# A change to a kernel

A Trainium2 kernel in raw Bass. Each change is traced through the code before it is run; then its result is given, and at the end why.

## The inputs

From the reference program:

~~~python
D_MODEL = 1024
BATCH = 1
SEQ = 256
DEPTH = 1
GRID_W = 64
CTX_LEN = 256
HEAD_DIM = 64
N_Q_HEADS = 8
N_KV_HEADS = 2
Q_GROUP = N_Q_HEADS // N_KV_HEADS
ATT_Q_W = N_Q_HEADS * HEAD_DIM
ATT_KV_W = N_KV_HEADS * HEAD_DIM
Q_BLOCK = 128
ROPE_THETA = 10000.0
ROPE_AXIS_DIM = HEAD_DIM // 2
HY_W = D_MODEL // 4
HY_ORDER = 2
HY_SHORT = 3
HY_BANDS = 16
HY_EMB = 2 * HY_BANDS + 1
HY_FFN = 64
HY_DECAY_TARGET = 1e-2
HY_DECAY_SHORT_PCT = 0.3
HY_DECAY_LONG_PCT = 1.5
FN_GROUPS = 4
FN_GROUP_W = D_MODEL // 16
FN_W = FN_GROUPS * FN_GROUP_W
MIX_W = ATT_Q_W + HY_W + FN_W
N_BRANCH = 3
OFF_Q = 0
OFF_K = OFF_Q + ATT_Q_W
OFF_V = OFF_K + ATT_KV_W
OFF_HY = OFF_V + ATT_KV_W
OFF_FN = OFF_HY + (HY_ORDER + 1) * HY_W
OFF_GATE = OFF_FN + FN_W
IN_W = OFF_GATE + N_BRANCH * D_MODEL
N_EXPERTS = 16
EXPERT_FF = 2 * D_MODEL
CAPACITY_FACTOR = 2
EPS = 1e-6
DEPTH_2 = 2
RWKV_WIDTH = D_MODEL // 4
RWKV_HEADS = RWKV_WIDTH // HEAD_DIM
RWKV_DECAY_LORA = 64
RWKV_ICLR_LORA = 64
MLA_V = 64
def setup_inputs(seed=0):
    out = dict(first_inputs(seed))
    for name, value in second_inputs(seed + 1).items():
        if name != "x":
            out[name + "_2"] = value
    return out
def setup_inputs(seed=0):
    import zlib
    import numpy as np
    out = dict(_drawn_inputs(seed))
    spreads = {}
    factors = {'ctx': 3.986,
     'norm1_g': 5.975,
     'norm2_g': 6.934,
     'q_gain': 8.0,
     'k_gain': 8.0,
     'hy_short_b': 7.852,
     'hy_f_b1': 6.227,
     'hy_f_b2': 5.088,
     'hy_f_freq': 8.0,
     'rwkv_w_up_2': 8.0,
     'rwkv_a_up_2': 3.103,
     'rwkv_k_k_2': 5.522,
     'rwkv_k_a_2': 5.595,
     'rwkv_ln_g_2': 8.0,
     'rwkv_ln_b_2': 8.0,
     'mla_q_norm_g_2': 8.0,
     'mla_kv_norm_g_2': 8.0,
     'ret_gn_g_2': 7.663}
    for name, (base, spread) in spreads.items():
        noise = np.random.default_rng([zlib.crc32(name.encode()), seed]).standard_normal(out[name].shape)
        drawn = base * np.exp(spread * noise) if base else spread * noise
        out[name] = jnp.asarray(drawn.astype(out[name].dtype))
    for name, factor in factors.items():
        out[name] = (out[name] * factor).astype(out[name].dtype)
    return out
~~~

## The kernel

This version passes the check below. Parts that the changes do not touch are left out, as marked.

~~~python
from contextlib import ExitStack
import numpy as np
import concourse.bass as bass
from concourse import mybir
P = 128
D = 1024
KD = D // P
T = 256
NT = T // P
HEAD = 64
E = 16
CAP = 2 * T // E
# ... lines 13 to 28 left out
MUL, ADD, SUB, MAX = ALU.mult, ALU.add, ALU.subtract, ALU.max
def shape_tables():
# ... lines 31 to 107 left out
    out["tri"] = np.stack([s_ < t_, s_ > t_, s_ <= t_, s_ > t_], 1)
# ... lines 109 to 111 left out
    out["slots"] = np.broadcast_to(np.arange(1, CAP + 1), (P, CAP))
# ... lines 113 to 115 left out
PACKS = dict(
    mixer_consts=dict(tri=(4, P), level_fwd=(8, P), level_bwd=(8, P), ahead=(NT, T), behind=(NT, T),
# ... lines 118 to 123 left out
    at, out = 0, {}
# ... lines 125 to 162 left out
    at, out = 0, {}
# ... lines 164 to 167 left out
def host_layout(i):
    def pad(a):
        return np.concatenate([a, np.zeros((P - a.shape[0],) + a.shape[1:], a.dtype)], 0)
    rows = lambda a: a.reshape(-1, P, a.shape[-1]).transpose(1, 0, 2).reshape(P, -1)
# ... lines 172 to 188 left out
    o["small1"] = np.concatenate([pad(i["hy_f_w1"][0]), pad(i["hy_f_w2"][0]), pad(i["hy_f_w3"][0]),
                                  rows(i["w_router"][0])], 1)
    o["positions"] = np.broadcast_to(i["positions_2"].reshape(1, T), (P, T))
# ... lines 192 to 199 left out
    tiles = np.concatenate([wi[..., :kpe], wi[..., kpe + 32:], wi[..., kpe:kpe + 32], gap,
                            np.zeros(wi.shape[:2] + (P,), wi.dtype)], 2).reshape(*wi.shape[:2], 24, P)
    o["w_in_2"] = panels(tiles[:, :, [j for pair in IN_PAIRS for j in pair]].reshape(*wi.shape[:2], -1), 16)
    o["w_out_2"] = panels(i["w_out_2"], 16)
    o["vec2"] = np.stack([np.concatenate([
# ... lines 205 to 208 left out
        np.broadcast_to(i["ret_log_rate_2"][l].reshape(1, 8), (P, 8))], 1) for l in range(2)])
    o["small2"] = np.stack([np.concatenate([
        i["rwkv_w_up_2"][l].reshape(P, 256), i["rwkv_a_up_2"][l].reshape(P, 256), i["rwkv_g_up_2"][l],
        rows(i["mla_w_uq_2"][l]), rows(i["mla_w_ukv_2"][l])], 1) for l in range(2)])
# ... lines 213 to 236 left out
class Arena:
    def __init__(self, ring, cols):
        self.ring, self.at, self.cols = ring, 0, cols
    def take(self, *dims, rows=P):
# ... lines 241 to 243 left out
        a = self.ring[0:rows, self.at:self.at + n]
# ... lines 245 to 257 left out
def attention(nc, c, ps, ar, q_of, k_of, v_of, out_of, n_heads, n_keys):
    kt = n_keys // P
    with Stage(nc, "attention") as st:
# ... lines 261 to 265 left out
        scored, lowest, exped, inverted, scaled, turned, copied, mixed, stored = (st.sem(n) for n in (
            "scored", "lowest", "exped", "inverted", "scaled", "turned", "copied", "mixed", "stored"))
        units = [(h, t) for h in range(n_heads) for t in range(NT)]
        with st.block() as block:
            @block.tensor
            def _(pe):
                def scores(u):
                    h, t = units[u]
                    if u >= 4:
                        pe.wait_ge(exped, u - 3)
                    pe.matmul(ps[u % 4][:, 0:n_keys], q_of(h, t), k_of(h), start=True, stop=True).then_inc(scored, 1)
                def turn(u):
                    pe.wait_ge(scaled, u + 1)
                    if u >= 2:
                        pe.wait_ge(copied, u - 1)
# ... lines 281 to 284 left out
                def mix(h):
                    pe.wait_ge(copied, 2 * h + 2)
                    if h >= 2:
                        pe.wait_ge(stored, h - 1)
# ... lines 289 to 301 left out
            def _(ve):
                def head(u):
                    ve.wait_ge(scored, u + 1)
                    if u >= 4:
                        ve.wait_ge(exped, u - 3)
                    ve.tensor_reduce(low[:, u % 4:u % 4 + 1], ps[u % 4][:, 0:n_keys], AX.X, MAX,
                                     negate=True).then_inc(lowest, 1)
                def tail(u):
                    ve.wait_ge(exped, u + 1)
# ... lines 311 to 320 left out
            def _(sc):
                def turn_out(u):
# ... lines 323 to 326 left out
                    sc.activation(probT[:, h % 2, :, t * P:(t + 1) * P],
                                  ps[4 + u % 2][:, 0:n_keys].rearrange("p (j n) -> p j n", n=P),
                                  ACT.Copy).then_inc(copied, 1)
                def store(h):
                    sc.wait_ge(mixed, h + 1)
                    o = out_of(h)
                    sc.activation(o[1], ps[6 + h % 2][o[0]:o[0] + HEAD, 0:T], ACT.Copy).then_inc(stored, 1)
                for u in range(len(units) + 6):
                    if u < len(units):
# ... lines 336 to 338 left out
                        sc.activation(prob[:, u % 4], ps[u % 4][:, 0:n_keys], ACT.Exp, bias=low[:, u % 4:u % 4 + 1],
                                      accum_out=tot[:, u % 4:u % 4 + 1]).then_inc(exped, 1)
# ... lines 341 to 355 left out
class LongConv:
    def __init__(self, sems, c, ps, bufs, cst, spec, n, z, bias, gate, out):
        self.c, self.ps, self.cst, self.n, self.z, self.bias, self.gate, self.out = c, ps, cst, n, z, bias, gate, out
        self.turned, self.copied, self.transformed, self.products, self.mixed, self.inverse, self.gated = sems
# ... lines 360 to 367 left out
    def pe_transform(self, pe):
        pe.wait_ge(self.copied, self.n + 1)
# ... lines 370 to 382 left out
    def dve_copy(self, ve):
        ve.wait_ge(self.turned, self.n + 1)
        ve.tensor_copy(self.zt, self.ps[0].rearrange("p (a b) -> p a b", b=T)).then_inc(self.copied, 1)
    def dve_mix(self, ve):
        f1, f2, s, bank = self.f1, self.f2, self.spec, lambda f: self.ps[1 + f][:, 0:T]
# ... lines 388 to 406 left out
        self.cst, self.positions, self.tables = cst, positions, tables
# ... lines 408 to 435 left out
def project_in(nc, c, ps, ring, extra, I, cst, tables, xT, hT, vec, cond, mod, gain, proj, kv, spare, in_slots, in_loaded,
               consts_here):
    with Stage(nc, "project_in") as st:
# ... lines 439 to 446 left out
        rows = st.sb("rows", [P, 2 * P])
# ... lines 448 to 452 left out
        slots, turns, first, tiles = 6, 3, 2, 4
# ... lines 454 to 456 left out
        with st.block() as block:
# ... lines 458 to 473 left out
            def _(pe):
# ... lines 475 to 482 left out
                def turn(n):
# ... lines 484 to 486 left out
                    for j in range(2):
                        mm = pe.transpose(ps[7][:, j * P:(j + 1) * P], rows[:, j * P:(j + 1) * P], c["ident"])
# ... lines 489 to 511 left out
            def _(sc):
# ... lines 513 to 515 left out
                def tile_rows(n):
# ... lines 517 to 519 left out
                    sc.activation(rows, ps[5][:, 0:2 * P], ACT.Copy).then_inc(rows_out, 1)
# ... lines 521 to 562 left out
def project_out(nc, c, ps, I, ring, extra, early, late, xT, h, mod, gain, proj, mix, router, expert_slots, expert_loaded,
                final_g, t, cond, kv, spec, ctx_h):
    with Stage(nc, "project_out") as st:
# ... lines 566 to 576 left out
        rows = st.sb("rows", [P, 2 * P])
# ... lines 578 to 584 left out
        with st.block() as block:
            @block.sync
            def _(sp):
                for slot, src, sem in late:
                    sp.dma_start(slot, src).then_inc(sem, 16)
# ... lines 590 to 609 left out
            def _(pe):
# ... lines 611 to 618 left out
                def turn(n):
# ... lines 620 to 622 left out
                    for j in range(2):
                        mm = pe.transpose(ps[7][:, j * P:(j + 1) * P], rows[:, j * P:(j + 1) * P], c["ident"])
# ... lines 625 to 650 left out
            def _(sc):
                for q in range(KD):
                    d.act_added(sc, q, 0, 0)
                    if q in sum_behind:
# ... lines 655 to 657 left out
                        sc.activation(rows, ps[5][:, 0:2 * P], ACT.Copy).then_inc(rows_out, 1)
# ... lines 659 to 704 left out
def prepare_heads(nc, c, ps, ar, cst, vec, q, kv, k_other, v_tok):
# ... lines 706 to 710 left out
    with Stage(nc, "heads") as st:
# ... lines 712 to 714 left out
        with st.block() as block:
# ... lines 716 to 743 left out
            def _(ve):
# ... lines 745 to 750 left out
                for g, w in enumerate((1, 2, 2)):
                    tiles = lambda a: a[:, 0:w * T].rearrange("p (a b) -> p a b", b=T)
                    wide = lambda a: a.unsqueeze(1).broadcast_to([P, w, T])
# ... lines 754 to 760 left out
def hyena_fourier(nc, c, ps, ar, cst, vec, spec, x, fx, hy_out, fn_out, early):
# ... lines 762 to 765 left out
    with Stage(nc, "hyena") as st:
        sems = [st.sem(n) for n in ("turned", "copied", "transformed", "products", "mixed", "inverse", "gated")]
# ... lines 768 to 773 left out
        with st.block() as block:
            @block.sync
            def _(sp):
                for slot, src, sem in early:
                    sp.dma_start(slot, src).then_inc(sem, 16)
# ... lines 779 to 849 left out
def moe(nc, c, ps, cst, hT, place_of, x_sel, slot, slot_loaded, src, xT, gate, pool, w_ff, ff_here, x_gain):
# ... lines 851 to 853 left out
    with Stage(nc, "moe") as st:
# ... lines 855 to 874 left out
        highest, exped, shared, turned, chain, placed, placed_t, numbers_here = (
            st.sem(k) for k in ("highest", "exped", "shared", "turned", "chain", "placed", "placed_t", "numbers_here"))
# ... lines 877 to 886 left out
        with st.block() as block:
            @block.sync
            def _(sp):
                sp.dma_start(numbers, cst["slots"]).then_inc(numbers_here, 16)
                for u in range(6, slots):
                    sp.dma_start(slot[u], src[0, u]).then_inc(slot_loaded[u], 16)
                for r in range(slots, 2 * n):
                    sp.wait_ge(panel_done, r - slots + 1)
                    sp.dma_start(slot[r % slots], src[r // n, r % n]).then_inc(slot_loaded[r % slots], 16)
                sp.dma_start(ff_slot(pool, 0), w_ff[0]).then_inc(ff_here[0], 16)
                with sp.Fori(1, E // 2) as i:
                    for r in range(2 * n):
                        sp.wait_ge(panel_done, i * 2 * n + (r + 1 - slots))
                        sp.dma_start(slot[r % slots], src[i * 2 + r // n, r % n]).then_inc(slot_loaded[r % slots], 16)
# ... lines 901 to 1016 left out
            def _(sc):
# ... lines 1018 to 1030 left out
                for t in range(NT):
                    sc.wait_ge(highest, NT)
                    sc.activation(e1[:, t], ps[t][:, 0:E], ACT.Exp, bias=top[:, t:t + 1],
                                  accum_out=tot[:, t:t + 1]).then_inc(exped, 1)
# ... lines 1035 to 1042 left out
                for t in range(NT):
                    sc.wait_ge(weighted, t + 1)
                    sc.activation(w_tok[:, t, :, 1:4], w_tok[:, t, :, 0:1].broadcast_to([P, E, 3, CAP]), ACT.Copy)\
# ... lines 1046 to 1058 left out
            def _(ve):
# ... lines 1060 to 1080 left out
                ve.wait_ge(exped, NT)
# ... lines 1082 to 1097 left out
                for lo, hi in ((0, head), (head, E)):
                    for t in range(NT):
                        ve.tensor_tensor(sel[:, t, lo:hi], placeT[:, t, lo:hi].unsqueeze(2).broadcast_to([P, hi - lo, CAP]),
                                         numbers.unsqueeze(1).broadcast_to([P, hi - lo, CAP]), ALU.is_equal)\
                            .then_inc(chosen, 1)
                ve.wait_ge(h_turned, 4)
                for t in range(NT):
                    ve.wait_ge(chosen, NT + t + 1)
                    ve.tensor_tensor(w_tok[:, t, :, 0], sel[:, t], aff[:, t].unsqueeze(2).broadcast_to([P, E, CAP]),
# ... lines 1107 to 1132 left out
class Dense:
    def __init__(self, st, c, ring, ps, xT, hT, name, buffers=None, loaded=None, before=0):
        self.c, self.ps, self.xT, self.hT = c, ps, xT, hT
        self.before = before
# ... lines 1137 to 1163 left out
    def act_root(self, sc, m, sums=KD):
        sc.wait_ge(self.summed, sums * (m + 1))
        _, _, bank = self.norm(m)
# ... lines 1167 to 1170 left out
    def act_square_folded(self, sc, m, k):
        if k >= 4:
            sc.wait_ge(self.folded, 6 * m + max(1, k - 4))
        elif m:
# ... lines 1175 to 1182 left out
        _, _, bank = self.norm(m)
# ... lines 1184 to 1190 left out
        _, out, _ = self.norm(m)
# ... lines 1192 to 1195 left out
    def act_norm(self, sc, m, shift, sums=KD):
# ... lines 1197 to 1203 left out
        x, out, _ = self.norm(m)
# ... lines 1205 to 1210 left out
    def dve_lead_shift(self, ve, shift):
        ve.tensor_copy(self.lead[:, :, T:T + 1], shift[:, 0:KD].unsqueeze(2)).then_inc(self.led, 1)
    def dve_lead(self, ve, q, gain):
        ve.tensor_scalar(self.lead[:, q, 0:T], self.xT[:, q], gain[:, q:q + 1], None, MUL).then_inc(self.led, 1)
    def pe_lead(self, pe, w, m, sums, order=range(8)):
# ... lines 1216 to 1224 left out
    def dve_lead_out(self, ve, outs, col):
        for j in range(2):
            bank = self.ps[(0, 7)[j]]
            ve.tensor_copy(col[:, j:j + 1], bank[:, T:T + 1])
            ve.tensor_tensor(outs[j], bank[:, 0:T], self.rstd, MUL).then_inc(self.lead_scaled, 1)
    def pe_lead_pair(self, pe, m, sums, order=range(8)):
# ... lines 1231 to 1233 left out
    def act_lead_gate(self, sc, col):
        sc.wait_ge(self.lead_scaled, 1)
        sc.activation(self.silu[:, 0], self.silu[:, 0], ACT.Silu, bias=col[:, 0:1]).then_inc(self.silu_done, 1)
    def dve_lead_gate(self, ve, hid, col):
        ve.wait_ge(self.panel_done, 1)
        self.dve_lead_out(ve, (self.silu[:, 0], hid[:, 0]), col)
        ve.wait_ge(self.lead_scaled, 2)
        ve.wait_ge(self.silu_done, 1)
        ve.scalar_tensor_tensor(hid[:, 0], hid[:, 0], col[:, 1:2], self.silu[:, 0], ADD, MUL).then_inc(self.bank_free, 1)
# ... lines 1243 to 1282 left out
    def dve_add(self, ve, q, n, gain, norm, m, lead_gain=None):
# ... lines 1284 to 1289 left out
        elif q >= 2:
# ... lines 1291 to 1296 left out
class LayerIn:
    def __init__(self, st, c, l, ring, buffers, ff_here, ps, xT, hT, cond, vec, small, mod, gain, proj, mix, consts, cst,
# ... lines 1299 to 1309 left out
        rows = st.sb("rows", [P, 3, 2 * P])
        acc = consts[:, 0:3 * D].rearrange("p (t n) -> p t n", t=3)
        at = SLOTS * BLK * P
# ... lines 1313 to 1346 left out
        gate_made, gate_out, v_turned, v_copied, halves, exped, q_ready = (
            st.sem(n) for n in ("gate_made", "gate_out", "v_turned", "v_copied", "halves", "exped", "q_ready"))
# ... lines 1349 to 1384 left out
        def turn(pe, n):
# ... lines 1386 to 1388 left out
            for j in range(2):
                mm = pe.transpose(ps[7][:, j * P:(j + 1) * P], rows[:, n % 3, j * P:(j + 1) * P], c["ident"])
# ... lines 1391 to 1505 left out
        def tile_rows(sc, n):
# ... lines 1507 to 1509 left out
            sc.activation(rows[:, n % 3], ps[5][:, 0:2 * P], ACT.Copy).then_inc(rows_out, 1)
        def scalar(sc, beside_last):
# ... lines 1512 to 1575 left out
            for u in range(4):
                for n in range(NT):
                    col = slice(n * P, (n + 1) * P)
                    plus, minus = hb[:, u, n, 0:1], hb[:, u, n, 1:2]
                    sc.activation(b["e1"][:, u, col], cx[:, u, col], ACT.Exp, bias=plus, scale=-rate)
                    sc.activation(b["e2"][:, u, col], cs[:, u, col], ACT.Exp, bias=minus, scale=rate)
                    if u < 2:
                        sc.activation(b["e3"][:, u, col], cs[:, u, col], ACT.Exp, bias=plus, scale=-rate)
            sc.activation(b["ehalf"], hb[:, :, :, 1], ACT.Exp).then_inc(exped, 1)
# ... lines 1585 to 1630 left out
        def vector(ve):
# ... lines 1632 to 1707 left out
            for u in range(4):
                for n in range(NT):
                    col = slice(n * P, (n + 1) * P)
                    m = ve.tensor_tensor_scan(cs[:, u, col], b["sw"][:, u, col], c["zeros"], 0.0, ADD, ADD)
# ... lines 1712 to 1733 left out
            ve.wait_ge(exped, 1)
# ... lines 1735 to 1750 left out
            ve.tensor_copy(b["k"][HEAD:96], ps[7][HEAD:96, 0:T].unsqueeze(1).broadcast_to([32, 8, T]))
            wide = lambda x: x.unsqueeze(1).broadcast_to([96, 2, T])
# ... lines 1753 to 1770 left out
class LayerOut:
    def __init__(self, st, c, l, ring, buffers, ff_here, ps, xT, hT, mod, gain, mix, hid, out_slots, w_ff, after, lead):
# ... lines 1773 to 1775 left out
        col = st.sb("out_col", [P, 2])
# ... lines 1777 to 1820 left out
        def scalar(sc):
# ... lines 1822 to 1827 left out
            d.act_lead_gate(sc, col)
# ... lines 1829 to 1837 left out
        def vector(ve):
# ... lines 1839 to 1846 left out
            d.dve_lead_gate(ve, hid, col)
# ... lines 1848 to 1869 left out
class Store:
    def __init__(self, st, c, ring, buffers, ps, xT, hT, gain, rows, out):
        d = self.d = Dense(st, c, ring, ps, xT, hT, "store", buffers, [])
        gained, turned, by_act, by_dve, stored = (st.sem(n) for n in ("gained", "turned", "by_act", "by_dve", "stored"))
        outs = out.rearrange("(t p) (h d) -> p t h d", p=P, h=2)
        root, rstd = d.root[:, 0:NT], d.root[:, 2:2 + NT]
        bank = lambda t, h: ps[(0, 1, 2, 7)[2 * h + t]]
# ... lines 1877 to 1883 left out
        def sums(pe):
            pe.wait_ge(d.folded, 6)
            pe.wait_ge(d.squared, KD)
            for t in range(NT):
                col = slice(t * P, (t + 1) * P)
                pe.matmul(ps[6][:, t:t + 1], d.rstd[:, col], c["ones"][:, 0:1], start=True, stop=False)
                mm = pe.matmul(ps[6][:, t:t + 1], d.sq[:, 3, col], c["ones"][:, 0:1], start=False, stop=True)
# ... lines 1891 to 1894 left out
        def scalar(sc):
# ... lines 1896 to 1899 left out
            for t in range(NT):
                sc.activation(rows[:, t, 0], bank(t, 0), ACT.Identity, scale=rstd[:, t:t + 1]).then_inc(by_act, 1)
        def vector(ve):
# ... lines 1903 to 1905 left out
            for t in range(NT):
                ve.tensor_scalar(rows[:, t, 1], bank(t, 1), rstd[:, t:t + 1], None, MUL).then_inc(by_dve, 1)
        def sync(sp):
            for t in range(NT):
                sp.wait_ge(by_act, t + 1)
                sp.dma_start(outs[:, t, 0], rows[:, t, 0]).then_inc(stored, 16)
                sp.wait_ge(by_dve, t + 1)
                sp.dma_start(outs[:, t, 1], rows[:, t, 1]).then_inc(stored, 16)
            sp.wait_ge(stored, 64)
        self.sync, self.tensor, self.scalar, self.vector = sync, tensor, scalar, vector
        self.dve_chunk, self.turn = dve_chunk, turn
class Spectrum:
    def __init__(self, st, c, ps, cst, src, vec, spec):
        self.c, self.ps, self.cst, self.src, self.vec, self.spec = c, ps, cst, src, vec, spec
# ... lines 1920 to 1923 left out
        self.masked = st.sb("masked", [P, P])
# ... lines 1925 to 1937 left out
    def sync_first(self, sp):
        sp.dma_start(self.small, self.src).then_inc(self.first_here, 16)
        sp.dma_start(self.feats, self.cst["hy_feats"]).then_inc(self.first_here, 16)
    def sync_later(self, sp):
        for dst, name in ((self.window, "hy_window"), (self.masked, "ones_but_first"), (self.dft, "dft_filter")):
            sp.dma_start(dst, self.cst[name]).then_inc(self.later_here, 16)
# ... lines 1944 to 1958 left out
    def pe_sizes(self, pe):
        pe.wait_ge(self.sized, 1)
        pe.wait_ge(self.later_here, 48)
        for j in range(4):
            mm = pe.matmul(self.ps[0], self.masked if j == 2 else self.c["ones"], self.size[:, j % 2, j // 2],
# ... lines 1964 to 1987 left out
    def dve_window(self, ve):
        ve.wait_ge(self.later_here, 48)
        for t in range(NT):
            for j in range(2):
                ve.wait_ge(self.filtered, 2 * t + j + 1)
                ve.tensor_tensor(self.filt[:, t, j].rearrange("p (o c) -> p o c", o=2),
                                 self.ps[2 + 2 * t + j].rearrange("p (o c) -> p o c", o=2),
                                 self.window[:, t].unsqueeze(1).broadcast_to([P, 2, T]), MUL)\
# ... lines 1996 to 2004 left out
def front(nc, c, ps, ring, extra, I, cst, vec, cond, xT, ctxT, hT, mod, gain, spec, slots, loaded, consts, consts_here):
    v = lambda k: vec[:, V1[k][0]:V1[k][1]]
    n_panels, per_tile, width, tiles = 8, KD // 2, 2 * P, 2
    rows = hT.rearrange("p k n -> p (k n)").rearrange("p (g t d) -> p g t d", g=2, t=NT)
    streams = ((xT, hT[:, :, 0:T]), (ctxT, hT[:, :, T:2 * T]))
    with Stage(nc, "front") as st:
        spectrum = Spectrum(st, c, ps, cst, I["small1"][:, 0:SM1["router"][0]], vec, spec)
        sums = st.sb("sums", [P, width])
# ... lines 2013 to 2016 left out
        ident_here, turned_x, copied, panel_done, sums_out, turned, added = (
            st.sem(k) for k in ("ident_here", "turned_x", "copied", "panel_done", "sums_out", "turned", "added"))
# ... lines 2019 to 2024 left out
        with st.block() as block:
            @block.sync
            def _(sp):
                sp.dma_start(c["ident"], cst["ident"]).then_inc(ident_here, 16)
                for g, src in enumerate((I["x"], I["ctx"])):
                    for t in range(NT):
                        sp.dma_start(rows[:, g, t], src[t * P:(t + 1) * P, :]).then_inc(row_here[2 * g + t], 16)
# ... lines 2032 to 2046 left out
            def _(pe):
# ... lines 2048 to 2067 left out
                for n, (g, t, h) in enumerate(jobs):
                    pe.wait_ge(row_here[2 * g + t], 16)
                    if n >= 4:
                        pe.wait_ge(copied, n - 3)
                    for k in range(4):
                        f = (4 * h + k) * P
                        mm = pe.transpose(ps[2 + n % 4][:, k * P:(k + 1) * P], rows[:, g, t, f:f + P], c["ident"])
# ... lines 2075 to 2097 left out
            def _(sc):
# ... lines 2099 to 2103 left out
                def squares(g):
                    for k in range(KD):
                        sc.wait_ge(copied, 4 * g + 4)
# ... lines 2107 to 2130 left out
            def _(ve):
# ... lines 2132 to 2139 left out
                for n, (g, t, h) in enumerate(jobs):
                    ve.wait_ge(turned_x, n + 1)
                    ve.tensor_copy((xT, ctxT)[g][:, 4 * h:4 * h + 4, t * P:(t + 1) * P],
                                   ps[2 + n % 4].rearrange("p (k n) -> p k n", n=P)).then_inc(copied, 1)
# ... lines 2144 to 2168 left out
    ring = pool[:, KD * 2 * T:KD * 2 * T + RING_COLS]
# ... lines 2170 to 2197 left out
            more = s2.sb("more", [P, 4 * D])
# ... lines 2199 to 2205 left out
class Mixers:
    def __init__(self, st, c, l, ring, ps, cst, proj, tables, vec, xT, gate, mix, b, mark, slots, loaded, w_out, enter):
        sem = lambda k: st.sem(f"m{l}_{k}")
        scored, lowest, exped, inverted, scaled, turned, copied, mixed, stored = (sem(n) for n in (
            "scored", "lowest", "exped", "inverted", "scaled", "turned", "copied", "mixed", "stored"))
        swapped, by_sin, by_cos, tok_turned, tok_out = (sem(n) for n in (
            "swapped", "by_sin", "by_cos", "tok_turned", "tok_out"))
        made, masked, first_off, xt_ready, offs = (sem(n) for n in ("made", "masked", "first_off", "xt_ready", "offs"))
# ... lines 2214 to 2225 left out
        rows_of = lambda half: slice(half * HEAD, (half + 1) * HEAD)
# ... lines 2227 to 2230 left out
        prob = ring[:, mark:mark + 4 * T].rearrange("p (a b) -> p a b", b=T)
        probT = ring[:, mark + 4 * T:mark + 8 * T].rearrange("p (a b c) -> p a b c", a=2, b=NT)
        tok = ring[:, 0:8 * P].rearrange("p (a b c) -> p a b c", a=2, b=2)
        abT, akT, t1 = four(8 * P), four(24 * P), four(40 * P)
        bkT, bbT, xt = four(mark), four(mark + 16 * P), four(mark + 32 * P)
        turned_x = t1.rearrange("p a b c -> p (a b c)").rearrange("p (a b) -> p a b", b=T)[:, 0:4]
        score = t1.rearrange("p a b c -> p a (b c)").rearrange("p a (t n) -> p a t n", t=NT)
        ret_values = ring[:, mark + 48 * P:mark + 52 * P].rearrange("p (t n) -> p t n", t=NT)
        decay = [ring[:, at:at + 2 * T].rearrange("p (t n) -> p t n", t=NT)
                 for at in (28 * T, 30 * T, mark + 26 * T, mark + 28 * T)]
        off = four(MIXED_AT + 9 * T)
        rhs, neg_p = (ring[:, MIXED_AT + (21 + 4 * m) * T:MIXED_AT + (25 + 4 * m) * T]
                      .rearrange("p (a b c) -> p a b c", a=4, b=4) for m in range(2))
        x_inv = four((SLOTS + 1) * BLK * P)
        n_sq, n_root = (ring[:, at:at + 4 * T].rearrange("p (m a b) -> p m a b", m=2, a=2) for at in (2 * T, 6 * T))
        ret_x, gates, ret_y, bonus, y_gain = (proj[:, a:e] for a, e in ((14, 18), (20, 22), (9, 11), (11, 13), (22, 24)))
        zs, kh, rh, v_tok, ehalf = b["zs"], b["kh"], b["rh"], b["v_tok"], b["ehalf"]
        r, k, vv, y = (zs[:, 2 * j:2 * j + 2] for j in range(4))
        y_gate, rwkv_mix, ret_mix_rows = b["gate"], mix[:, 0:2], mix[:, 6:8]
        kinds = ((b["bt"], kh, abT), (b["kt"], kh, akT), (b["kt"], rh, bkT), (b["bt"], rh, bbT))
        n_units = 16
        units = [(h, t) for h in range(8) for t in range(NT)]
        score_bank = lambda u: ps[(0, 3, 1, 2)[u % 4]]
        turn_bank = lambda u: ps[4 + u % 2]
# ... lines 2255 to 2261 stand in the diff
        halves = lambda g: (low_rows, high_rows) if g // 2 == 0 else (high_rows, low_rows)
        levels = (cst["level_fwd"], cst["level_bwd"])
        mask = lambda g, n: levels[g // 2][:, n].unsqueeze(1).broadcast_to([P, 4, P])
        part = lambda i, j: ps[i][:, j * P:(j + 1) * P]
        quad = lambda i: ps[i].rearrange("p (a b) -> p a b", b=P)
        order = [(0, 0), (1, 1), (0, 1), (1, 0)]
        head = lambda half, pair: slice((2 * pair + half) * HEAD, (2 * pair + half + 1) * HEAD)
        read_bank = lambda n, half: ps[((0, 2), (1, 5))[n][half]]
        early_bank = lambda q: ps[(6, 5)[q % 2]]
        mean_bank, sum_bank = (ps[0], ps[4]), (ps[1], ps[3])
        normed = (y, ret_y)
        def sync(sp):
# ... lines 2274 to 2277 left out
        def scores(pe, u):
# ... lines 2279 to 2281 left out
            if u >= 4:
                pe.wait_ge(exped, u - 3)
# ... lines 2284 to 2294 left out
        def tensor(pe):
            def turn(u):
                pe.wait_ge(scaled, u + 1)
                if u >= 2:
                    pe.wait_ge(copied, u - 1)
# ... lines 2300 to 2302 left out
            def values(h):
                pe.wait_ge(copied, 2 * h + 2)
                if h >= 2:
                    pe.wait_ge(stored, h - 1)
# ... lines 2307 to 2317 left out
            for u in range(n_units + 5):
# ... lines 2319 to 2323 left out
                    turn(u - 3)
                if u == n_units:
                    pe.wait_ge(exped, 13)
                    turn_tok(1, ps[0])
                if u == n_units + 1:
                    pe.wait_ge(exped, 14)
                    for j in range(4):
                        mm = pe.transpose(ps[3][:, j * P:(j + 1) * P], proj[:, 18 + j % 2, j // 2 * P:(j // 2 + 1) * P],
                                          c["ident"])
                    mm.then_inc(tok_turned, 1)
                if u == n_units + 3:
                    pe.wait_ge(exped, 16)
                    turn_tok(0, ps[2])
# ... lines 2337 to 2353 stand in the diff
                    pe.wait_ge(xt_ready, n + 1)
                    pe.wait_ge(tok_out, 3)
                else:
                    pe.wait_ge(updated, n - 3)
                if n >= 2:
                    pe.wait_ge(x_made, n - 1)
                for j in range(4):
                    mm = pe.transpose(part(2 + n % 2, j), xt[:, n % 4, j], c["ident"])
                mm.then_inc(x_turned, 1)
            def first(n):
                if n < steps - 4:
                    pe.wait_ge(offs, n + 1)
                pe.wait_ge(x_made, n + 1)
# ... lines 2367 to 2373 stand in the diff
                        mm = pe.matmul(part(n % 2, j), off[:, n % 4, j], x_inv[:, n % 4, j], start=True, stop=True)
                    else:
                        mm = pe.matmul(part(n % 2, j)[q, p], abT[p, n % 4, j, q], x_inv[p, n % 4, j, p], start=True,
                                       stop=True)
                mm.then_inc(t1_made, 1)
            def second(n):
                pe.wait_ge(t1_copied, n + 1)
# ... lines 2381 to 2387 stand in the diff
                        mm = pe.matmul(part(4 + n % 2, j), t1[:, n % 4, j], xt[:, n % 4, j], start=True, stop=True)
                    else:
                        mm = pe.matmul(part(4 + n % 2, j)[p, q], t1[q, n % 4, j, p], xt[q, n % 4, j, q], start=True,
                                       stop=True)
                mm.then_inc(product_made, 1)
            def early_out(q):
                w = slots[q // 2].rearrange("p (b n) -> p b n", n=P)
                if q % 2 == 0:
                    pe.wait_ge(loaded[q // 2], 16 * l + 16)
                if q >= 2:
                    pe.wait_ge(out_added, q - 1)
                elif q == 1:
                    pe.wait_ge(updated, steps)
                else:
                    pe.wait_ge(masked, n_products)
# ... lines 2403 to 2405 left out
            def tell(s, from_state):
                d, n = order[s]
                for half in range(2):
                    if s and not from_state:
                        pe.wait_ge(rhs_out, 2 * (s - 1) + half + 1)
                    elif not s:
                        pe.wait_ge(t1_copied, steps - 1 + half)
                    for pair in range(2):
                        o = ps[half][:, pair * HEAD:(pair + 1) * HEAD]
                        if from_state:
                            mm = pe.matmul(o, kh[rows_of(half), 2 * d + pair, n * P:(n + 1) * P],
                                           state[rows_of(half), d, pair], start=False, stop=True, skip_group_check=True)
                        else:
                            mm = pe.matmul(o, akT[:, 2 * d + n, 2 * half + pair], v_tok[:, n, head(half, pair)],
                                           start=pair == 0, stop=s < 2, skip_group_check=True)
# ... lines 2421 to 2434 left out
            def carry(s):
                d, n = order[s]
                pe.wait_ge(negated, s + 1)
                for half in range(2):
                    for pair in range(2):
                        ch = slice(pair * P + half * HEAD, pair * P + half * HEAD + HEAD)
                        o = ps[3 + d][rows_of(half), pair * HEAD:(pair + 1) * HEAD]
                        pe.matmul(o, tok[:, 0, d, ch], v_tok[:, n, head(half, pair)], start=True, stop=False)
                        mm = pe.matmul(o, tok[:, 1, d, ch], neg_p[:, 2 * d + n, 2 * half + pair], start=False, stop=True)
                mm.then_inc(carried, 1)
            def ret_score(h):
                rows = rows_of(h % 2)
# ... lines 2447 to 2451 left out
                for t in range(NT):
                    mm = pe.matmul(ps[7][:, t * T:(t + 1) * T], proj[rows, 16 + h // 2, t * P:(t + 1) * P],
                                   proj[rows, 14 + h // 2], start=True, stop=True)
                mm.then_inc(ret_scored, 1)
            def ret_values_of(h):
                pe.wait_ge(weighted, h + 1)
                for t in range(NT):
                    mm = pe.matmul(ps[3 + h // 2][rows_of(h % 2), T:2 * T], ret_values[:, t, h * HEAD:(h + 1) * HEAD],
                                   score[:, h, t], start=t == 0, stop=t == NT - 1)
                mm.then_inc(ret_mixed, 1)
            def read_chunks(n):
                for half in range(2):
                    for pair in range(2):
                        o = read_bank(n, half)[rows_of(half), pair * P:(pair + 1) * P]
                        for d in range(2):
                            g, j = 2 * d + n, 2 * half + pair
                            pe.matmul(o, v_tok[:, n, head(half, pair)], bkT[:, g, j], start=pair == d == 0, stop=False,
                                      skip_group_check=True)
                            pe.matmul(o, neg_p[:, g, j], bbT[:, g, j], start=False, stop=False, skip_group_check=True)
            def read_states(n):
                for half in range(2):
                    for pair in range(2):
                        o = read_bank(n, half)[rows_of(half), pair * P:(pair + 1) * P]
                        mm = pe.matmul(o, state[rows_of(half), 1 - n, pair],
                                       rh[rows_of(half), 2 * (1 - n) + pair, n * P:(n + 1) * P], start=False, stop=True,
# ... lines 2477 to 2492 left out
            for n in range(steps + 1):
# ... lines 2494 to 2499 left out
                if n == 4:
                    pe.wait_ge(multiplied, 2)
                    pe.wait_ge(masked, n_products)
# ... lines 2503 to 2549 left out
        def exponent(sc, u):
# ... lines 2551 to 2553 left out
            sc.activation(prob[:, u % 4], score_bank(u)[:, 0:T], ACT.Exp, bias=low[:, u % 4:u % 4 + 1],
                          accum_out=tot[:, u % 4:u % 4 + 1]).then_inc(exped, 1)
# ... lines 2556 to 2558 left out
        def scalar(sc):
            def turn_out(u):
# ... lines 2561 to 2564 left out
                sc.activation(probT[:, h % 2, :, t * P:(t + 1) * P],
                              turn_bank(u)[:, 0:T].rearrange("p (j n) -> p j n", n=P), ACT.Copy).then_inc(copied, 1)
            def store(h):
                sc.wait_ge(mixed, h + 1)
                sc.activation(mix[head_rows(h), 2 + h // 2], mix_bank(h)[head_rows(h), 0:T], ACT.Copy).then_inc(stored, 1)
            for u in range(n_units + 6):
# ... lines 2571 to 2576 left out
                if u == n_units + 2:
                    sc.wait_ge(tok_turned, 1)
                    sc.activation(tok[:, 1], ps[0].rearrange("p (a b) -> p a b", b=2 * P), ACT.Copy).then_inc(tok_out, 1)
                if u == n_units + 3:
                    sc.wait_ge(tok_turned, 2)
                    sc.activation(ret_values.rearrange("p t (k n) -> p (t k) n", n=P), quad(3), ACT.Copy)\
                        .then_inc(tok_out, 1)
                if u == n_units + 4:
                    sc.wait_ge(tok_turned, 3)
                    sc.activation(tok[:, 0], ps[2].rearrange("p (a b) -> p a b", b=2 * P), ACT.Copy).then_inc(tok_out, 1)
# ... lines 2587 to 2630 left out
        def vector(ve):
            link = Chain(ve, chain)
            def lowest_of(u):
                ve.wait_ge(scored, u + 1)
                if u >= 4:
                    ve.wait_ge(exped, u - 3)
                ve.tensor_reduce(low[:, u % 4:u % 4 + 1], score_bank(u)[:, 0:T], AX.X, MAX, negate=True)\
                    .then_inc(lowest, 1)
            def scale(u):
                ve.wait_ge(exped, u + 1)
# ... lines 2641 to 2643 left out
            def rotate(n):
                j = n % 2
                x, to = ret_x[:, 2 * j:2 * j + 2], turned_x[:, 2 * j:2 * j + 2]
                wide = lambda a: a.unsqueeze(1).broadcast_to([P, 2, T])
                if n < 2:
                    ve.wait_ge(swapped, 2)
                    ve.tensor_tensor(to, ps[6 + j].rearrange("p (a b) -> p a b", b=T), wide(tables[:, 0, 1]), MUL)\
                        .then_inc(by_sin, 1)
                elif n < 4:
                    ve.tensor_tensor(x, x, wide(tables[:, 0, 0]), MUL).then_inc(by_cos, 1)
                else:
                    ve.wait_ge(by_cos, j + 1)
                    ve.wait_ge(by_sin, 2)
                    ve.tensor_tensor(x, x, to, ADD).then_inc(by_cos, 1)
            for u in range(n_units + 1):
                if u < n_units:
                    lowest_of(u)
                if u >= 1:
                    scale(u - 1)
# ... lines 2663 to 2676 stand in the diff
                    for j in range(2):
                        ve.scalar_tensor_tensor(bonus[:, j], r[:, j], v("r_k", j), k[:, j], MUL, MUL).then_inc(multiplied, 1)
                if n == 2:
                    ve.wait_ge(rated, 1)
                    ve.tensor_scalar(lg, lg, -1.0, None, MUL).then_inc(signed, 1)
                    ve.wait_ge(signed, 1)
                    ve.wait_ge(opened, 1)
                    for j in range(2):
                        ve.tensor_scalar(gates[:, j], gates[:, j], v("gn_g", j), None, MUL)
                if n == 6:
                    ve.wait_ge(bonus_summed, 1)
                    ve.tensor_tensor(bonus, ps[7].rearrange("p (a b) -> p a b", b=T), vv, MUL).then_inc(bonus_out, 1)
                if n == 7:
# ... lines 2690 to 2710 left out
            for s, (d, n) in enumerate(order):
# ... lines 2712 to 2721 left out
                if s < 2:
                    ve.wait_ge(carried, s + 1)
                    for pair in range(2):
                        u = 2 * d + pair
                        ve.tensor_scalar(state[:, d, pair], ps[3 + d][:, pair * HEAD:(pair + 1) * HEAD],
# ... lines 2727 to 2736 left out
                ve.wait_ge(read, n + 1)
                ve.tensor_copy(y[0:HEAD, :, n * P:(n + 1) * P],
                               read_bank(n, 0)[0:HEAD, 0:2 * P].rearrange("p (a b) -> p a b", b=P)).then_inc(y_by_dve, 1)
            ve.wait_ge(rooted, 1)
            link(ve.reciprocal(flat(n_root[:, 1]), flat(n_root[:, 1])))
            ve.tensor_tensor(ret_mix_rows, ret_y, n_root[:, 1], MUL).then_inc(ret_done, 1)
            centre(0, 2)
            ve.wait_ge(squared, 2)
            link(ve.tensor_tensor(y, y, y_gain, MUL))
            ve.wait_ge(rooted, 2)
            link(ve.reciprocal(flat(n_root[:, 0]), flat(n_root[:, 0])))
            link(ve.tensor_tensor(y, y, n_root[:, 0], MUL))
            ve.tensor_tensor(rwkv_mix, y, bonus, ADD)
# ... lines 2750 to 2756 stand in the diff
                pool.tensor_tensor(xt[:, g], c["ident"].unsqueeze(1).broadcast_to([P, 4, P]), xt[:, g], SUB)\
                    .then_inc(xt_ready, 1)
        self.sync, self.tensor, self.scalar, self.vector, self.gpsimd = sync, tensor, scalar, vector, gpsimd
        self.tensor_beside, self.scalar_beside = tensor_beside, scalar_beside
def mixer_buffers(tr, ring, mix):
    at, b = MIXED_AT, {}
    tiles = lambda first, n: ring[:, first:first + n * T].rearrange("p (a b) -> p a b", b=T)
    for name, n in dict(zs=9, sw=4, a=4, kh=4, kt=4, bt=4, rh=4).items():
        b[name] = tiles(at, n)
        at += n * T
    mark = at
    for name, n in dict(kk=2, sq=2, root=2, cs=4, cx=4, kmod=4).items():
        b[name] = tiles(at, n)
# ... lines 2770 to 2780 left out
    return b, mark
def dense_buffers(st):
    return [st.sb(k, [P, n, T]) for k, n in (("sq", 4), ("root", 1), ("rstd", 1), ("silu", 3))]
def second_block(nc, c, ps, pool, I, cst, vec1, cond, xT, tables, t, ff_here, out):
# ... lines 2785 to 2787 left out
    ring = pool[:, KD * T:]
    small = ring[:, MIX_COLS:]
    with Stage(nc, "trunk") as tr:
# ... lines 2791 to 2798 left out
        b, mark = mixer_buffers(tr, ring, mix)
# ... lines 2800 to 2808 left out
        def mixers(st, l, enter):
            return Mixers(st, c, l, ring, ps, cs, proj, tables, vec, xT, mod[:, 40:48], mix, b, mark, w_out_slots, w_out_here,
# ... lines 2811 to 2929 left out
~~~

## The check

Each version is built for the chip and then run in the instruction-level simulator with its race detector on. The run must end, and the outputs must be finite and agree with the reference within bounds. A version can fail by a data race, a semaphore race, a deadlock, NaN or inf, wrong values, a read of memory that it has not written, or a refusal by the build. The simulator fills memory that was never written with NaN and refuses most reads of bytes that still belong to an earlier tile. The race detector takes semaphore waits and drains, with what follows from them, as order. Queue order serves between TensorE's matmuls and transposes, except in the row-tile case below; on another engine it does not order a compute instruction's write after an earlier compute instruction's read, whatever the distance. It also counts as data races, when nothing orders them, two engines on one PSUM bank and 32-partition quadrant, reads included; two matmuls from different row tiles of one tiling mode into one bank and quadrant; and two Pool instructions in which different Q7 cores both read or both write the same 16 partitions, the cores being counted from each operand's start partition. A wait on an engine's compute instruction covers its earlier compute instructions. Most reads of SBUF or PSUM bytes last written under another tensor's name are refused, padding included.

## Change 1, to the kernel above

~~~diff
--- before.py
+++ after.py
@@ -2255,7 +2255,7 @@
         mix_bank = lambda h: ps[6 + h % 2]
         head_rows = lambda h: rows_of(h % 2)
         product_bank = lambda m: ps[(5, 6, 7, 1, 4, 0)[m % 6]]
-        n_products = 32
+        n_products = 16
         last = 6
         steps = 4 * last
         full, low_rows, high_rows = slice(0, P), slice(0, HEAD), slice(HEAD, P)
@@ -2337,17 +2337,19 @@
             def products(g):
                 d, n = g // 2, g % 2
                 col = slice(n * P, (n + 1) * P)
-                for i in range(8):
-                    m = 8 * g + i
-                    src, dst, _ = kinds[i // 2]
-                    rows = rows_of(i % 2)
+                for i in range(4):
+                    m = 4 * g + i
+                    src, dst, _ = kinds[i]
                     if m >= 6:
                         pe.wait_ge(masked, m - 5)
                     elif m:
                         pe.wait_ge(*((stored, 7), (stored, 8), (exped, 15), (copied, 15), (tok_out, 1))[m - 1])
-                    for pair in range(2):
-                        mm = pe.matmul(product_bank(m)[:, pair * P:(pair + 1) * P], src[rows, 2 * d + pair, col],
-                                       dst[rows, 2 * d + pair, col], start=True, stop=True)
+                    for half in range(2):
+                        rows = rows_of(half)
+                        for pair in range(2):
+                            j = 2 * half + pair
+                            mm = pe.matmul(product_bank(m)[:, j * P:(j + 1) * P], src[rows, 2 * d + pair, col],
+                                           dst[rows, 2 * d + pair, col], start=True, stop=True)
                     mm.then_inc(made, 1)
             def turn_x(n):
                 if n < 4:
@@ -2367,7 +2369,7 @@
                 if n >= 2:
                     pe.wait_ge(t1_copied, n - 1)
                 else:
-                    pe.wait_ge(masked, (n_products - 2, n_products - 4)[n])
+                    pe.wait_ge(masked, (n_products - 4, n_products)[n])
                 p, q = halves(n % 4)
                 for j in range(4):
                     if n < steps - 4:
@@ -2381,7 +2383,7 @@
                 if n >= 2:
                     pe.wait_ge(updated, n - 1)
                 else:
-                    pe.wait_ge(masked, (n_products - 3, n_products - 1)[n])
+                    pe.wait_ge(masked, (n_products - 5, n_products - 3)[n])
                 p, q = halves(n % 4)
                 for j in range(4):
                     if n < steps - 4:
@@ -2663,14 +2665,13 @@
                 if 1 <= u < 7:
                     rotate(u - 1)
             for g in range(4):
-                for i in range(8):
-                    m = 8 * g + i
-                    tri = cst["tri"][:, g // 2 + (2 if i >= 4 else 0)].unsqueeze(1).broadcast_to([P, 2, P])
+                for i in range(4):
+                    m = 4 * g + i
+                    tri = cst["tri"][:, g // 2 + (2 if i >= 2 else 0)].unsqueeze(1).broadcast_to([P, 4, P])
                     ve.wait_ge(made, m + 1)
-                    ve.tensor_tensor(kinds[i // 2][2][:, g, 2 * (i % 2):2 * (i % 2) + 2],
-                                     product_bank(m)[:, 0:2 * P].rearrange("p (a b) -> p a b", b=P), tri, MUL)\
+                    ve.tensor_tensor(kinds[i][2][:, g], product_bank(m).rearrange("p (a b) -> p a b", b=P), tri, MUL)\
                         .then_inc(masked, 1)
-                ve.wait_ge(masked, 8 * g + 2)
+                ve.wait_ge(masked, 4 * g + 1)
                 ve.tensor_tensor(off[:, g], abT[:, g], mask(g, 1), MUL).then_inc(offs, 1)
             def between(n):
                 if n == 1:
@@ -2750,7 +2751,7 @@
         def gpsimd(pool):
             for g in range(4):
                 firsts = levels[g // 2][:, 0]
-                pool.wait_ge(masked, 8 * g + 2)
+                pool.wait_ge(masked, 4 * g + 1)
                 pool.tensor_tensor(xt[:, g], abT[:, g], firsts.unsqueeze(1).broadcast_to([P, 4, P]), MUL)\
                     .then_inc(first_off, 1)
                 pool.wait_ge(first_off, g + 1)
~~~

### Trace

1. The hunks, in order.
- Hunk 1: `n_products` goes from 32 to 16. It feeds waits on `masked` in `first`, `second`, `early_out` and at `n == 4`.
- Hunk 2: `products(g)` runs 4 trips instead of 8, with `m = 4 * g + i`. One product now holds four matmuls, `half` outside and `pair` inside, into columns `j * P:(j + 1) * P` of `product_bank(m)`. It touches banks 5, 6, 7, 1, 4, 0 and the semaphores `made`, `masked`.
- Hunk 3: `first(0)`, `first(1)` wait on `masked` 12 and 16 (banks 0, 1).
- Hunk 4: `second(0)`, `second(1)` wait on `masked` 11 and 13 (banks 4, 5).
- Hunk 5: the VectorE mask reads the whole bank and writes `kinds[i][2][:, g]`; `tri` is broadcast to `[P, 4, P]`; the `off` wait becomes `4 * g + 1`.
- Hunk 6: the GpSimd wait on `masked` becomes `4 * g + 1`.

2. Shapes and values. A bank holds 512 fp32 columns and `j` runs 0..3, so columns 0..511 are all written. Before, product `i` used kind `i // 2` and half `i % 2`, and went to slots `2 * half` and `2 * half + 1` of the destination. Now `j = 2 * half + pair` gives the same slot. The mask index moved from `i >= 4` (kinds 2, 3) to `i >= 2` (kinds 2, 3). The values land where they did. The `tensor_tensor` has one PSUM input and one SBUF input, which is legal on VectorE. Each matmul has `start=True, stop=True`; that clears bits and leaves the neighbouring columns' data in place.

3. Bank reuse among products. The banks by `m` are: 0→5, 1→6, 2→7, 3→1, 4→4, 5→0, 6→5, 7→6, 8→7, 9→1, 10→4, 11→0, 12→5, 13→6, 14→7, 15→1. For `m >= 6` the line `pe.wait_ge(masked, m - 5)` applies. At m=6 it waits for 1, the mask of m=0 on bank 5. At m=11 it waits for 6, the mask of m=5 on bank 0. At m=15 it waits for 10, the mask of m=9 on bank 1. Each is the previous reader of that bank. VectorE waits `made >= m + 1`, and `made` rides on the last of the four matmuls. The Trainium skill, "TensorE: Matmul & The Clock Gate", states that matmuls start and end in program order, so that increment covers all four.

4. First use of the banks, now with the upper 256 columns too. The tuple of waits is unchanged and still indexed by `m - 1` for m=1..5.
- m=1, bank 6: `stored >= 7` is `store(6)` on `mix_bank(6)`, bank 6.
- m=2, bank 7: `stored >= 8` is `store(7)`, bank 7.
- m=3, bank 1: `exped >= 15` is unit 14, `score_bank(14)` = `ps[1]`.
- m=4, bank 4: `copied >= 15` is unit 14, `turn_bank(14)` = `ps[4]`.
- m=5, bank 0: `tok_out >= 1` is the copy out of `ps[0]`.
These waits go by bank, so the wider write is covered. `rotate` reads all of `ps[6]` and `ps[7]` at u=1, 2, early in the VectorE stream; `values` later writes those banks in both versions. The wait for m=0 on bank 5 is `pe.wait_ge(copied, 2 * h + 2)` in `values` at h=7; the call of `values` stands in lines left out.

5. The waits of `first` and `second`. The last products per bank are m=11 (bank 0), m=15 (bank 1), m=10 (bank 4), m=12 (bank 5). Their masks bring `masked` to 12, 16, 11, 13. The new tuples give `16 - 4 = 12`, `16`, `16 - 5 = 11`, `16 - 3 = 13`. All four agree. As a cross-check, the old values 30, 28, 29, 31 match old m=29, 27, 28, 30 on banks 0, 1, 4, 5. The waits on `masked, n_products` in `early_out` and at `n == 4` now ask for 16, which is the total of increments.

6. The waits on `abT`. `abT[:, g]` is now written whole at i=0, m=4g, which brings `masked` to `4 * g + 1`. Both the VectorE wait before `off` and the GpSimd wait before `xt` use that value: 1, 5, 9, 13. `xt` is `four(mark + 32 * P)`, apart from `bkT` at `mark` and `bbT` at `mark + 16 * P`. `off[:, g]` is still issued after all masks of group g. GpSimd now starts after the first mask of a group, and it started after the second of eight before; both points are the end of kind 0.

7. Semaphores and deadlock. `made` has 16 increments from TensorE alone and `masked` has 16 from VectorE alone, each in a single ordered stream. Product m waits on mask m-6, and mask m waits on product m, so no cycle arises. Other uses of `made` or `masked` in lines left out cannot be checked.

8. Neighbours on TensorE inside one product. Do two row tiles now write one bank? `rows_of(0)` is partitions 0..63 and `rows_of(1)` is 64..127. The operands `src[rows, ...]` and `dst[rows, ...]` have K=64, so the row tile follows `half`. For m=0:
- j=0, 1: rows 0..63, output `ps[5][:, 0:128]` and `ps[5][:, 128:256]`.
- j=2, 3: rows 64..127, output `ps[5][:, 256:384]` and `ps[5][:, 384:512]`.
All outputs span 128 partitions, so all four quadrants of bank 5 are written by both row tiles, in one tiling mode (64 rows by 128 columns). Between j=1 and j=2 the loop has only `rows = rows_of(half)`: no wait, no drain, no increment. The one increment, `mm.then_inc(made, 1)`, comes after j=3.

9. Is that pair ordered some other way? The check accepts queue order between TensorE instructions except across row tiles, and counts two matmuls from different row tiles of one tiling mode into one bank and quadrant as a data race. Disjoint columns do not help. The Trainium skill, "PSUM — Partial Sum Buffer", states that different row tiles cannot access one bank at the same time, that software has to synchronize them, and that the collision was measured on trn2. In the old loop each product used one half only, and consecutive `m` fell on different banks, which kept the two tiles apart; a bank came round after six products, with the same half and behind the `masked` wait. The merge removes that separation. The conflict is present in each of the 16 products, first at g=0, m=0, between j=1 and j=2 on bank 5.

10. Weighing. Shapes, indices, mask choice and all the rescaled waits agree with the new numbering, and the printed lines give no ground for a refusal by the build, a deadlock or an unwritten read. One fault remains: unordered writes from row tiles 0..63 and 64..127 into the same PSUM bank and quadrants in `products`. It depends on no schedule, since no wait separates the two matmuls on any run, and it comes before any wrong value could reach an output. The forecast is a data race, reported at the first product of the first `Mixers` layer.

Verdict before the run: it fails with a data race (chance of passing: 4 in 100).

### Result

The version failed with a data race.

~~~text
PsumBankConflict: PSUM bank conflict (core 0): PE WRITE(bank5) and the earlier PE WRITE(bank5) both use PSUM bank 5, partitions 0-31, and nothing orders them: the earlier instruction is PE instruction #3534 and engine PE is only synchronized with PE instructions through #3526. PSUM collision: two Tensor Engine matmuls from different row tiles (stationary operands at SBUF partitions 0 and 64, tiling mode 64x128) write the same PSUM bank quadrant (partitions 0-127 and 0-127) without ordering. The PE array runs different row tiles of one tiling mode concurrently; on trn2 this is NRT error 1004 (PSUM_COLLISION) at 4 or more fp32 columns per matmul and silently wrong sums at 1-2 columns.
Prior Instruction I-5387 :  PE Matmult out=[dt.float32@bank5_set+128:[[512, 128], [1, 128]]] in=[dt.float32@pool_set+14848:[[32768, 64], [1, 128]], dt.float32@pool_set+16896:[[32768, 64], [1, 128]]] start_tensor_calc=True stop_tensor_calc=True tile_size=(64, 128) tile_position=(0, 0) 
Current Instruction I-5388 :  PE Matmult out=[dt.float32@bank5_set+256:[[512, 128], [1, 128]]] in=[dt.float32@pool_set+2111744:[[32768, 64], [1, 128]], dt.float32@pool_set+2113792:[[32768, 64], [1, 128]]] start_tensor_calc=True stop_tensor_calc=True tile_size=(64, 128) tile_position=(64, 0) 
~~~

## Trying a fix

Steps 8 and 9 already found this. I-5387 is j=1 of m=0 (bank5 columns from 128, tile_position (0, 0)); I-5388 is j=2 (columns from 256, (64, 0)). PE #3534 is unordered, since PE is synchronized only through #3526. A repair that keeps both halves in one bank needs a completion wait or an explicit drain between the halves of every product.

~~~diff
--- before.py
+++ after.py
@@ -2347,9 +2347,11 @@
                     for half in range(2):
                         rows = rows_of(half)
+                        if half:
+                            pe.wait_ge(made, 2 * m + 1)
                         for pair in range(2):
                             j = 2 * half + pair
                             mm = pe.matmul(product_bank(m)[:, j * P:(j + 1) * P], src[rows, 2 * d + pair, col],
                                            dst[rows, 2 * d + pair, col], start=True, stop=True)
-                    mm.then_inc(made, 1)
+                        mm.then_inc(made, 1)
             def turn_x(n):
                 if n < 4:
@@ -2669,5 +2671,5 @@
                     m = 4 * g + i
                     tri = cst["tri"][:, g // 2 + (2 if i >= 2 else 0)].unsqueeze(1).broadcast_to([P, 4, P])
-                    ve.wait_ge(made, m + 1)
+                    ve.wait_ge(made, 2 * m + 2)
                     ve.tensor_tensor(kinds[i][2][:, g], product_bank(m).rearrange("p (a b) -> p a b", b=P), tri, MUL)\
                         .then_inc(masked, 1)
~~~

Each half now increments `made`. TensorE waits for 2m+1 before it enters rows 64..127, and VectorE waits for 2m+2 before it masks the whole bank. The self-wait needs only an earlier matmul, so it adds no cycle. `made` ends at 32, as before the change, and no semaphore is added. The risks are an unseen use of `made` and an ordering lost by the earlier writes of `akT`, `bkT` and `bbT`. Both look small. Chance of passing: 87 in 100.

The patched version passed the check.

The run confirms that a wait between the halves orders the row tiles, and that no fault the check can see was hidden behind the first; the patched version was not run on a chip. It cures the fault. It gives up the overlap of the two halves within a product, and `made` is back at 32 increments, while the 16 whole-bank masks stay. The two hunks were tested only together. No other printed place needs the same mend.

## Why change 1 failed

The rule stands in the Trainium skill, "PSUM — Partial Sum Buffer": TensorE writes from different row tiles of one tiling mode into one bank and quadrant have to be ordered by software. Before the change, `rows = rows_of(i % 2)` gave each product one half, and a bank came round only after six products, with the same half and behind a wait on `masked`.

A chip would be harmed: the skill page measured error 1004 at 4 or more fp32 columns, and these matmuls write 128 (not run on a chip here).

The trace in hindsight. Steps 8 and 9 decided it, and the run bore them out. The bank table and the counts 12, 16, 11, 13 (old 30, 28, 29, 31) recount correctly. Step 4 rested on left-out lines for the first wait on bank 5, and step 7 for other uses of `made` and `masked`. The first run stopped at the conflict. The patched version ran to the end with the layout, the mask choice and the `masked` counts of steps 2, 5 and 6 unchanged, and its values agreed. The message names neither the product nor the layer, so step 10's placing is inferred from the order of issue.

To carry over. When a change packs more matmuls into one PSUM bank, list the start partition of the operands for each: matmuls from different row tiles of one tiling mode need separate banks or quadrants, or a wait for completion or an explicit drain between them, and disjoint columns do not count.
